# A change to a kernel

A Trainium2 kernel in Tile. Each change is traced through the code before it is run; then its result is given, and at the end why.

## The inputs

From the reference program:

~~~python
D_MODEL = 1024
BATCH = 1
SEQ = 256
DEPTH = 1
D_MIX = D_MODEL
ATTN_HEADS = 8
HEAD_DIM = 64
D_ATTN = ATTN_HEADS * HEAD_DIM
CONV_GROUPS = 8
D_CONV = D_MIX - D_ATTN
CONV_WIDTH = 3
IDX_HEADS = 8
IDX_DIM = 64
MAX_TOPK = 256
Q_BLOCK = 128
PEER_HEADS = 8
PEER_KEYS = 128
PEER_EXPERTS = PEER_KEYS * PEER_KEYS
PEER_HALF = 128
PEER_QDIM = 2 * PEER_HALF
PEER_TOPK = 16
EPS = 1e-6
SPLITS = [D_ATTN, D_ATTN, D_ATTN, D_CONV, D_CONV, D_CONV, IDX_HEADS * IDX_DIM, IDX_DIM, IDX_HEADS]
D_IN = sum(SPLITS)
kernel_name = "hybrid_dsa_shortconv_peer_block"
_drawn_inputs = setup_inputs
def setup_inputs(seed: int = 0) -> dict:
    key = jax.random.key(seed)
    ks = jax.random.split(key, 20)
    f32 = jnp.float32
    nrm = lambda k, shape, s: jax.random.normal(k, shape, f32) * s
    return {
        "x": nrm(ks[0], (BATCH, SEQ, D_MODEL), 1.0),
        "c": nrm(ks[1], (BATCH, D_MODEL), 1.0),
        "norm1_w": 1.0 + nrm(ks[2], (D_MODEL,), 0.02),
        "norm2_w": 1.0 + nrm(ks[3], (D_MODEL,), 0.02),
        "w_ada": nrm(ks[4], (D_MODEL, 6 * D_MODEL), D_MODEL ** -0.5),
        "b_ada": nrm(ks[5], (6 * D_MODEL,), 0.02),
        "w_in": nrm(ks[6], (D_MODEL, D_IN), D_MODEL ** -0.5),
        "q_norm_w": 1.0 + nrm(ks[7], (HEAD_DIM,), 0.02),
        "k_norm_w": 1.0 + nrm(ks[8], (HEAD_DIM,), 0.02),
        "conv_w": nrm(ks[9], (CONV_WIDTH, D_CONV), CONV_WIDTH ** -0.5),
        "conv_b": nrm(ks[10], (D_CONV,), 0.01),
        "attn_out_norm_w": 1.0 + nrm(ks[11], (D_ATTN,), 0.02),
        "conv_out_norm_w": 1.0 + nrm(ks[12], (D_CONV,), 0.02),
        "w_out": nrm(ks[13], (D_MIX, D_MODEL), D_MIX ** -0.5),
        "peer_wq": nrm(ks[14], (D_MODEL, PEER_HEADS * PEER_QDIM), D_MODEL ** -0.5),
        "peer_subkeys": nrm(ks[15], (PEER_HEADS, 2, PEER_KEYS, PEER_HALF), PEER_HALF ** -0.5),
        "peer_u": nrm(ks[16], (PEER_EXPERTS, D_MODEL), D_MODEL ** -0.5),
        "peer_v": nrm(ks[17], (PEER_EXPERTS, D_MODEL), PEER_HEADS ** -0.5),
    }
def setup_inputs(seed=0):
    import zlib
    import numpy as np
    out = dict(_drawn_inputs(seed))
    spreads = {}
    factors = {'norm2_w': 10.736,
     'q_norm_w': 8.0,
     'k_norm_w': 8.0,
     'conv_b': 8.0,
     'attn_out_norm_w': 12.183,
     'conv_out_norm_w': 13.36}
    for name, (base, spread) in spreads.items():
        noise = np.random.default_rng([zlib.crc32(name.encode()), seed]).standard_normal(out[name].shape)
        drawn = base * np.exp(spread * noise) if base else spread * noise
        out[name] = __import__('jax').numpy.asarray(drawn.astype(out[name].dtype))
    for name, factor in factors.items():
        out[name] = (out[name] * factor).astype(out[name].dtype)
    return out
~~~

## The kernel

This version passes the check below. Parts that the changes do not touch are left out, as marked.

~~~python
from contextlib import ExitStack
import numpy as np
import concourse.bass as bass
import concourse.tile as tile
from concourse import mybir
F32 = mybir.dt.float32
F32R = mybir.dt.float32r
I32 = mybir.dt.int32
U32 = mybir.dt.uint32
AF = mybir.ActivationFunctionType
OP = mybir.AluOpType
AX = mybir.AxisListType
PSUM = bass.MemoryType.PSUM
D = 1024
L = 256
KD = D // 128
NT = L // 128
H = 8
HD = 64
EPS = 1e-6
NEG = -3.4028234663852886e38
HID = -1.0e30
IDX_TOPK = 64
IDX_SCALE = (64 ** -0.5) * (8 ** -0.5)
ATT_SCALE = HD ** -0.5
NJ = 128
PAIRS = [16 // (a + 1) for a in range(16)]
NC2 = sum(PAIRS)
GT = 4
AHEAD = 2
BUDGET = 1.4
J0 = 64
ADA_AFTER = {n: 1 for n in (1, 2, 3, 4, 6, 8, 10, 12, 14, 17, 18, 20, 21, 22, 24, 25, 26, 28,
                            29, 30, 31, 32, 33, 34)}
def layout(a):
# ... lines 36 to 42 left out
    cols = [b_ada[1], b_ada[0], a["norm1_w"], b_ada[4], b_ada[3], a["norm2_w"]]
# ... lines 44 to 47 left out
    iw = w[:, :, 3648:3656]
    def stat(z):
        n = z.shape[2] // 128
        return z.reshape(KD, 128, n, 128).transpose(2, 1, 0, 3)
# ... lines 52 to 58 left out
    o["qk_w"] = np.stack([np.tile(a["q_norm_w"], 2), np.tile(a["k_norm_w"], 2)], axis=1)
# ... lines 60 to 67 left out
def flat(ap):
    return ap.rearrange("p a b -> p (a b)")
def body(tc, i, out, dbg=None):
    nc = tc.nc
    ctx = ExitStack()
    def pool(name, bufs=1, **kw):
        return ctx.enter_context(tc.tile_pool(name=name, bufs=bufs, **kw))
    def dump(name, ap):
        if dbg is not None and name in dbg:
            nc.sync.dma_start(out=dbg[name], in_=ap)
# ... lines 78 to 82 left out
    p_mm = pool("p_mm", 2, space=PSUM)
    p_g = pool("p_g", 2, space=PSUM)
    raw_pools = [raws]
    turn = [0]
    def load(src):
        turn[0] += 1
        raw = raw_pools[turn[0] % len(raw_pools)].tile([128, D], F32, name="raw")
        nc.sync.dma_start(out=raw, in_=src)
        return raw
    def split(hi, lo, src):
        nc.scalar.copy(hi, src)
        nc.vector.tensor_tensor(lo, src, hi.bitcast(F32), op=OP.subtract)
    def mm3(ps, a, b, first, last):
        nc.tensor.matmul(ps, a[0], b[0], start=first, stop=False)
        nc.tensor.matmul(ps, a[0], b[1], start=False, stop=False)
        nc.tensor.matmul(ps, a[1], b[0], start=False, stop=last)
# ... lines 99 to 101 left out
    def pump(depth):
        while queue and len(loaded) < depth:
            src, use = queue.pop(0)
            loaded.append((load(src), use))
    def advance():
        pump(1)
        raw, use = loaded.pop(0)
        if use is not None:
            use(raw)
            return
        hi = his.tile([128, D], F32R, name="hi")
        lo = los.tile([128, D], F32R, name="lo")
        split(hi, lo, raw)
        ahead.append((hi, lo))
    def fill(n=AHEAD, depth=1):
        while (queue or loaded) and len(ahead) < n:
            pump(depth)
            advance()
        pump(depth)
    def take():
        fill(1)
        return ahead.pop(0)
    ct = keep.tile([128, KD], F32, name="ct")
    nc.sync.dma_start(out=ct, in_=i["ct"])
    ones = keep.tile([128, 128], F32, name="ones")
    nc.vector.memset(ones, 1.0)
    iota = keep.tile([128, 128], F32, name="iota")
    nc.gpsimd.iota(iota, pattern=[[1, 128]], base=0, channel_multiplier=0,
                   allow_small_or_imprecise_dtypes=True)
    ident = keep.tile([128, 128], F32, name="ident")
    nc.gpsimd.affine_select(out=ident, in_=ones, pattern=[[-1, 128]], compare_op=OP.is_equal,
                            fill=0.0, base=0, channel_multiplier=1)
    eps = keep.tile([128, 1], F32, name="eps")
    nc.vector.memset(eps, EPS)
    sc = keep.tile([128, KD], F32, name="sc")
    xs = keep.tile([128, NT, D], F32, name="xs")
    gate2 = keep.tile([128, D], F32, name="gate2")
    h2h = keep.tile([128, KD, L], F32R, name="h2h")
    h2l = keep.tile([128, KD, L], F32R, name="h2l")
    p1 = ExitStack()
    p1.enter_context(tc.manual_schedule())
    def pool1(name, bufs=1, **kw):
        return p1.enter_context(tc.tile_pool(name=name, bufs=bufs, **kw))
# ... lines 145 to 148 left out
    raw_pools.append(raws1)
    def rstd(dst, ssq, n):
        nc.scalar.activation(out=dst, in_=ssq, func=AF.Sqrt, scale=1.0 / n, bias=eps)
        nc.vector.reciprocal(dst, dst)
    first = [(m, k) for m in (1, 0) for k in range(KD)]
    held = {}
    def ada_load():
        if first:
            mk = first.pop(0)
            held[mk] = load(i["w_ada"][mk])
    ada_load()
    nc.scalar.activation(out=sc, in_=ct, func=AF.Silu)
    for tb in range(NT):
        nc.sync.dma_start(out=xs[:, tb], in_=i["x"][tb * 128:(tb + 1) * 128])
    for _ in range(4):
        ada_load()
    cols = a1.tile([128, 6, KD], F32, name="cols")
    nc.gpsimd.dma_start(out=cols, in_=i["cols"])
    gate1 = a1.tile([128, D], F32, name="gate1")
    nc.gpsimd.memset(gate1, 0.0)
    nc.gpsimd.dma_start(out=gate1[0:1], in_=i["b_gate"][0:1])
    nc.gpsimd.memset(gate2, 0.0)
    nc.gpsimd.dma_start(out=gate2[0:1], in_=i["b_gate"][1:2])
    qkw2 = a1.tile([128, 2], F32, name="qkw2")
    nc.gpsimd.dma_start(out=qkw2, in_=i["qk_w"])
    cw = a1.tile([128, 4, 5], F32, name="cw")
    nc.gpsimd.dma_start(out=cw, in_=i["conv"])
    aow = a1.tile([128, 512], F32, name="aow")
    nc.gpsimd.dma_start(out=aow, in_=i["aow"].broadcast_to([128, 512]))
    def ada_row(acc, k):
        def use(raw):
            nc.vector.scalar_tensor_tensor(acc, raw, sc[:, k:k + 1], acc, op0=OP.mult, op1=OP.add)
        return use
    def fold(col, acc, each=None):
        ps = p_g.tile([128, KD], F32, name="pg")
        for n in range(KD):
            nc.tensor.matmul(ps[:, n:n + 1], acc[:, n * 128:n * 128 + 128], ones[:, 0:1], start=True, stop=True)
        return lambda: nc.vector.tensor_tensor(col, ps, col, op=OP.add)
    def first_row(acc, k):
        def use(raw):
            nc.vector.tensor_scalar(acc, raw, sc[:, k:k + 1], None, op0=OP.mult)
        return use
    acc = [w1.tile([128, D], F32, name=f"acc{m}") for m in range(2)]
    def ada_use(acc, k):
        return (ada_row if k else first_row)(acc, k)
    def ada_scale(m):
        nc.vector.scalar_tensor_tensor(cols[:, m], cols[:, m], 1.0, cols[:, m + 2], op0=OP.add, op1=OP.mult)
    hb = [w1.tile([128, D], F32, name=f"hb{tb}") for tb in range(NT)]
    xr = a1.tile([128, NT], F32, name="xr")
    ss2 = a1.tile([128, NT, 2], F32, name="ss2")
    h1 = [a1.tile([128, KD, L], F32R, name=n) for n in ("h1h", "h1l")]
    e0 = ExitStack()
    hT = e0.enter_context(tc.tile_pool(name="a0", bufs=1)).tile([128, KD, L], F32, name="hT")
    def normed(tb):
        nc.vector.tensor_tensor(xr[:, tb:tb + 1], ss2[:, tb, 0:1], ss2[:, tb, 1:2], op=OP.add)
        rstd(xr[:, tb:tb + 1], xr[:, tb:tb + 1], D)
        for g in range(2):
            s = slice(g * 512, (g + 1) * 512)
            nc.vector.tensor_scalar(hb[tb][:, s], xs[:, tb, s], xr[:, tb:tb + 1], None, op0=OP.mult)
    def sumsq(tb, g):
        s = slice(g * 512, (g + 1) * 512)
        nc.scalar.activation(out=hb[tb][:, s], in_=xs[:, tb, s], func=AF.Square, accum_out=ss2[:, tb, g:g + 1])
    def transposed(tb, use=None):
        for g in range(2):
            pt = p_mm.tile([128, 4, 128], F32, name="mm")
            for k in range(4):
                c = (g * 4 + k) * 128
                nc.tensor.transpose(pt[:, k], hb[tb][:, c:c + 128], ident)
            if use is None:
                nc.scalar.copy(hT[:, g * 4:g * 4 + 4, tb * 128:tb * 128 + 128], pt)
            else:
                use(tb, g, pt)
    folds = []
    for n, (m, k) in enumerate([(m, k) for m in (1, 0) for k in range(KD)]):
        ada_use(acc[m], k)(held.pop((m, k)))
        ada_load()
        if k == KD - 1:
            folds.append(fold(cols[:, 1 - m], acc[m]))
        if n == 2:
            for tb in range(NT):
# ... lines 229 to 234 left out
    W = [(i["w_ik"][0].rearrange("p k c -> p (k c)"), None)]
    W += [(i["w_iq"][n].rearrange("p k c -> p (k c)"), None) for n in range(4)]
    W += [(i["w_kv"][0, u, kh].rearrange("p k c -> p (k c)"), None) for u in range(2) for kh in range(2)]
    W += [(i["w_q"][n].rearrange("p k c -> p (k c)"), None) for n in range(4)]
    W += [(i["w_kv"][1, u, kh].rearrange("p k c -> p (k c)"), None) for u in range(2) for kh in range(2)]
    W += [(i["w_c"][n, z].rearrange("p k c -> p (k c)"), None) for n in range(4) for z in range(3)]
    W += [(i["w_out"][n], None) for n in range(KD)]
    W += [(i["wq"][hp].rearrange("p k c -> p (k c)"), None) for hp in range(16)]
    W += [(i["pu"][j].rearrange("p k c -> p (k c)"), None) for j in range(NJ)]
    ada = [(i["w_ada"][2, k], ada_row(gate1, k)) for k in range(KD)]
    ada += [(i["w_ada"][m, k], ada_use(acc[m - 3], k)) for m in (4, 3) for k in range(KD)]
    for n, w in enumerate(W):
        queue.append(w)
        for _ in range(ADA_AFTER.get(n, 0)):
            queue.append(ada.pop(0))
    assert not ada
    for j in range(NJ):
        if j >= 16 and j % 8 == 0 and j < 80:
            k = (j - 16) // 8
            queue.append((i["w_ada"][5, k], ada_row(gate2, k)))
        queue.append((i["pv"][j], None))
    fill(2, 6)
    for f in folds:
        f()
    ada_scale(0)
    for k in range(KD):
        v = hT[:, k]
        if k % 2 == 0:
            nc.vector.tensor_scalar(v, v, cols[:, 0, k:k + 1], cols[:, 1, k:k + 1], op0=OP.mult, op1=OP.add)
        else:
            nc.scalar.activation(out=v, in_=v, func=AF.Identity, scale=cols[:, 0, k:k + 1],
                                 bias=cols[:, 1, k:k + 1])
        split(h1[0][:, k], h1[1][:, k], v)
    dump("h1h", h1[0].bitcast(F32))
    e0.close()
    wa = pool1("wa", 2)
    a2 = pool1("a2")
    iqT = a1.tile([128, 4, L], F32, name="iqT")
    ikT = a1.tile([128, L], F32, name="ikT")
    iwT = a1.tile([128, L], F32, name="iwT")
    iwt = a1.tile([128, NT, 8], F32, name="iwt")
    kn = a1.tile([128, NT, 512], F32, name="kn")
    vt = a1.tile([128, NT, 512], F32, name="vt")
    kT = a1.tile([128, 4, L], F32, name="kT")
    qT = a1.tile([128, 4, L], F32, name="qT")
    ssk = a1.tile([128, NT, H], F32, name="ssk")
    rk = a1.tile([128, NT, H], F32, name="rk")
    rq = a1.tile([128, NT, H], F32, name="rq")
    qkw = a1.tile([128, 1], F32, name="qkw")
    nc.vector.tensor_scalar(qkw, qkw2[:, 0:1], qkw2[:, 1:2], ATT_SCALE, op0=OP.mult, op1=OP.mult)
    blk = a1.tile([128, 2], F32, name="blk")
    nc.vector.memset(blk, 0.0)
    nc.vector.memset(blk[0:64, 0:1], 1.0)
    nc.vector.memset(blk[64:128, 1:2], 1.0)
    ymh = a1.tile([128, KD, L], F32R, name="ymh")
    yml = a1.tile([128, KD, L], F32R, name="yml")
    yc = a1.tile([128, 4, L], F32, name="yc")
    rc = a1.tile([128, L], F32, name="rc")
    SS = [128 * (tb + 1) for tb in range(NT)]
    TS = [slice(tb * 128, tb * 128 + 128) for tb in range(NT)]
    isc = [a1.tile([128, SS[tb]], F32, name=f"isc{tb}") for tb in range(NT)]
    mb = [a1.tile([128, SS[tb]], F32, name=f"mb{tb}") for tb in range(NT)]
    state = {}
    def four(k):
        pp = (p_g, p_mm)[(k // 2) % 2]
        return pp, ("pg", "mm")[(k // 2) % 2]
    def indexer():
        ps = p_mm.tile([128, NT, 8], F32, name="mm")
        for tb in range(NT):
            nc.tensor.matmul(ps[:, tb], iwT[64:72, TS[tb]], ident[64:72, 64:72], start=True, stop=True)
        nc.vector.tensor_scalar(iwt, ps, IDX_SCALE, None, op0=OP.mult)
        yield
        prev = []
        for hp in range(5):
            cur = []
            if hp < 4:
                n = 0
                for h in (2 * hp, 2 * hp + 1):
                    for tb in range(NT):
                        p = slice((h % 2) * 64, (h % 2) * 64 + 64)
                        pp, tag = four(n)
                        n += 1
                        sp = pp.tile([128, SS[tb]], F32, name=tag)
                        nc.tensor.matmul(sp, iqT[p, hp, TS[tb]], ikT[p, :SS[tb]], start=True, stop=True)
                        cur.append((h, tb, sp))
            nxt = []
            for h, tb, sp in cur:
                rl = wk.tile([128, SS[tb]], F32, name=f"rl{tb}")
                nc.scalar.activation(out=rl, in_=sp, func=AF.Relu)
                nxt.append((h, tb, rl))
            for h, tb, rl in prev:
                if h == 0:
                    nc.vector.tensor_scalar(isc[tb], rl, iwt[:, tb, h:h + 1], None, op0=OP.mult)
                else:
                    nc.vector.scalar_tensor_tensor(isc[tb], rl, iwt[:, tb, h:h + 1], isc[tb],
                                                   op0=OP.mult, op1=OP.add)
            prev = nxt
            yield
        for tb in range(NT):
            nc.gpsimd.affine_select(out=isc[tb], in_=isc[tb], pattern=[[-1, SS[tb]]], compare_op=OP.is_ge,
                                    fill=NEG, base=tb * 128, channel_multiplier=1)
        yield
        mx = [a1.tile([128, 8], F32, name=f"mx{tb}") for tb in range(NT)]
        work = [a1.tile([128, SS[tb]], F32, name=f"work{tb}") for tb in range(NT)]
        cur = isc
        for r in range(IDX_TOPK // 8):
            for tb in range(NT):
                nc.vector.max(out=mx[tb], in_=cur[tb])
            for tb in range(NT):
                nc.vector.match_replace(out=work[tb], in_to_replace=mx[tb], in_values=cur[tb], imm_value=NEG)
            cur = work
            if r % 3:
                yield
        for tb in range(NT):
            nc.vector.tensor_tensor(mb[tb], work[tb], isc[tb], op=OP.is_equal)
        for tb in range(NT):
            nc.vector.tensor_scalar(mb[tb], mb[tb], HID, None, op0=OP.mult)
        state["mask"] = True
        yield
    def norms():
        rstd(rk, ssk, HD)
        rstd(rq, state["pq"], HD)
        for tb in range(NT):
            kv = kn[:, tb].rearrange("p (h d) -> p h d", d=64)
            nc.vector.tensor_tensor(kv, kv, rk[:, tb, :, None].to_broadcast([128, H, HD]), op=OP.mult)
        yield
        for tb in range(NT):
            pt = p_mm.tile([128, 4, 128], F32, name="mm")
            for n in range(4):
                nc.tensor.transpose(pt[:, n], kn[:, tb, n * 128:n * 128 + 128], ident)
            nc.scalar.activation(out=kT[:, :, TS[tb]], in_=pt, func=AF.Copy, scale=qkw)
        yield
    mxs = a1.tile([128, NT, H], F32, name="mxs")
    rs = a1.tile([128, NT, H], F32, name="rs")
    ssa = a1.tile([128, NT], F32, name="ssa")
    ra = a1.tile([128, NT], F32, name="ra")
    nm = a1.tile([128, NT, H], F32, name="nm")
    yas = []
    def attend(tb):
        S, t = SS[tb], TS[tb]
        ml = a2.tile([128, H, S], F32, name=f"ml{tb}")
        for g in range(2):
            for n in range(4):
                h = g * 4 + n
                p = slice((h % 2) * 64, (h % 2) * 64 + 64)
                pp, tag = four(n)
                sp = pp.tile([128, S], F32, name=tag)
                nc.tensor.matmul(sp, qT[p, h // 2, t], kT[p, h // 2, :S], start=True, stop=True)
                nc.vector.tensor_tensor_reduce(out=ml[:, h], in0=sp, in1=mb[tb], scale=1.0, scalar=NEG,
                                               op0=OP.add, op1=OP.max, accum_out=mxs[:, tb, h:h + 1])
            yield
        nc.vector.scalar_tensor_tensor(nm[:, tb], mxs[:, tb], -1.0, rq[:, tb], op0=OP.mult, op1=OP.mult)
        for h in range(H):
            nc.scalar.activation(out=ml[:, h], in_=ml[:, h], func=AF.Exp, scale=rq[:, tb, h:h + 1],
                                 bias=nm[:, tb, h:h + 1], accum_out=rs[:, tb, h:h + 1])
            if h % 2:
                yield
        nc.vector.reciprocal(rs[:, tb], rs[:, tb])
        pts = []
        for g in range(2):
            for sb in range(tb + 1):
                pt = p_mm.tile([128, 4, 128], F32, name="mm")
                for n in range(4):
                    nc.tensor.transpose(pt[:, n], ml[:, g * 4 + n, sb * 128:sb * 128 + 128], ident)
                sT = wa.tile([128, 4, 128], F32, name=f"sT{tb}{sb}")
                nc.scalar.copy(sT, pt)
                pts.append(sT)
            yield
        po = p_g.tile([128, H, HD], F32, name="pg")
        for h in range(H):
            for sb in range(tb + 1):
                nc.tensor.matmul(po[:, h], pts[(h // 4) * (tb + 1) + sb][:, h % 4],
                                 vt[:, sb, h * 64:h * 64 + 64], start=sb == 0, stop=sb == tb)
        ya = wa.tile([128, H, HD], F32, name="ya")
        nc.vector.tensor_tensor(ya, po, rs[:, tb, :, None].to_broadcast([128, H, HD]), op=OP.mult)
        yield
        sq = wk.tile([128, 512], F32, name="sq")
        nc.scalar.activation(out=sq, in_=flat(ya), func=AF.Square, accum_out=ssa[:, tb:tb + 1])
        yas.append(ya)
        yield
    def attend_out():
        rstd(ra, ssa, 512)
        for tb in range(NT):
            nc.vector.scalar_tensor_tensor(flat(yas[tb]), flat(yas[tb]), ra[:, tb:tb + 1], aow,
                                           op0=OP.mult, op1=OP.mult)
        yield
        for tb in range(NT):
            pt = p_mm.tile([128, 4, 128], F32, name="mm")
            for n in range(4):
                nc.tensor.transpose(pt[:, n], flat(yas[tb])[:, n * 128:n * 128 + 128], ident)
            split(ymh[:, 0:4, TS[tb]], yml[:, 0:4, TS[tb]], pt)
        yield
    def ev_copy(dst):
        def f(ps):
            nc.scalar.copy(dst, ps[0])
        return f
    def ev_ik(ps):
        nc.scalar.copy(ikT[0:64], ps[0][0:64])
        nc.scalar.copy(ikT[64:128], ps[0][0:64])
        nc.scalar.copy(iwT[64:72], ps[0][64:72])
    def ev_k(u):
        def f(ps):
            for tb in range(NT):
                dst = kn[:, tb, u * 256:u * 256 + 256]
                nc.scalar.copy(dst, ps[tb])
                sq = wk.tile([128, 4, 64], F32, name="sq")
                nc.scalar.activation(out=flat(sq), in_=dst, func=AF.Square)
                nc.vector.tensor_reduce(out=ssk[:, tb, u * 4:u * 4 + 4], in_=sq, axis=AX.X, op=OP.add)
        return f
    def ev_v(u):
        def f(ps):
            for tb in range(NT):
                nc.scalar.copy(vt[:, tb, u * 256:u * 256 + 256], ps[tb])
        return f
    def ev_q(n):
        def f(ps):
            nc.scalar.copy(qT[:, n], ps[0])
            sq = wk.tile([128, L], F32, name="sq")
            nc.scalar.activation(out=sq, in_=ps[0], func=AF.Square)
            if n == 0:
                state["pq"] = p_acc.tile([128, NT, H], F32, name="acc")
            def stat():
                for tb in range(NT):
                    nc.tensor.matmul(state["pq"][:, tb, 2 * n:2 * n + 2], sq[:, TS[tb]], blk,
                                     start=True, stop=True)
            state["stat"] = stat
        return f
    def ev_cc(n):
        def f(ps):
            state["cc"] = wk.tile([128, L], F32, name="cc")
            nc.scalar.copy(state["cc"], ps[0])
            state["up"] = wk.tile([128, L + 2], F32, name="up")
            nc.gpsimd.memset(state["up"][:, 0:2], 0.0)
        return f
    def ev_cx(n):
        def f(ps):
            up = state["up"]
            nc.vector.tensor_tensor(up[:, 2:], ps[0], state["cc"], op=OP.mult)
            y = yc[:, n]
            nc.vector.tensor_scalar(y, up[:, 0:L], cw[:, n, 0:1], cw[:, n, 3:4], op0=OP.mult, op1=OP.add)
            for j in range(1, 3):
                nc.vector.scalar_tensor_tensor(y, up[:, j:j + L], cw[:, n, j:j + 1], y, op0=OP.mult, op1=OP.add)
        return f
    def ev_cb(n):
        def f(ps):
            y = yc[:, n]
            nc.vector.tensor_tensor(y, ps[0], y, op=OP.mult)
            sq = wk.tile([128, L], F32, name="sq")
            nc.scalar.activation(out=sq, in_=y, func=AF.Square)
            if n == 0:
                state["pss"] = p_acc.tile([128, L], F32, name="acc")
            def stat():
                nc.tensor.matmul(state["pss"], ones, sq, start=n == 0, stop=n == 3)
            state["stat"] = stat
        return f
    def mm_T(ps, w, half):
        for k in range(half * 4, half * 4 + 4):
            s = slice(k * 128, k * 128 + 128)
            mm3(ps[0], (w[0][:, s], w[1][:, s]), (h1[0][:, k], h1[1][:, k]), k == 0, k == KD - 1)
    def mm_kv(kh):
        def f(ps, w, half):
            for k4 in range(half * 2, half * 2 + 2):
                k = kh * 4 + k4
                s = slice(k4 * 256, k4 * 256 + 256)
                for tb in range(NT):
                    mm3(ps[tb], (h1[0][:, k, TS[tb]], h1[1][:, k, TS[tb]]), (w[0][:, s], w[1][:, s]),
                        k == 0, k == KD - 1)
        return f
    jobs = [(mm_T, 1, ev_ik)]
    jobs += [(mm_T, 1, ev_copy(iqT[:, n])) for n in range(4)]
    for u in range(2):
        jobs += [(mm_kv(0), 2, None), (mm_kv(1), 0, ev_k(u))]
    jobs += [(mm_T, 1, ev_q(n)) for n in range(4)]
    for u in range(2):
        jobs += [(mm_kv(0), 2, None), (mm_kv(1), 0, ev_v(u))]
    for n in range(4):
        jobs += [(mm_T, 1, ev_cc(n)), (mm_T, 1, ev_cx(n)), (mm_T, 1, ev_cb(n))]
    side = []
    starts = {5: indexer(), 14: norms()}
    pend = None
    ps = None
    mid = None
    late = []
    for n, (mm, banks, ev) in enumerate(jobs):
        if n in starts:
            side.append(starts[n])
        if state.pop("mask", False):
            late += [attend(0), attend(1)]
        w = take()
        fill(AHEAD, 6)
        if banks:
            ps = [p_acc.tile([128, 256], F32, name="acc") for _ in range(banks)]
        mm(ps, w, 0)
        stat = state.pop("stat", None)
        if stat is not None:
            stat()
        if late and next(late[0], 0) == 0:
            late.pop(0)
        mm(ps, w, 1)
        if pend is not None:
            pend()
        pend = (lambda ev=ev, ps=ps: ev(ps)) if ev is not None else None
        if len(late) > 1 and next(late[1], 0) == 0:
            late.pop(1)
        for z in list(side):
            if next(z, 0) == 0:
                side.remove(z)
    pend()
    def row_done(acc):
        for n in range(2):
            s = slice(n * 512, (n + 1) * 512)
            ps = p_mm.tile([128, 512], F32, name="mm")
            nc.tensor.matmul(ps, ones, acc[:, s], start=True, stop=True)
            nc.scalar.copy(acc[:, s], ps)
    def conv_out():
        rstd(rc, state["pss"], 512)
        for n in range(4):
            y = yc[:, n]
            nc.vector.tensor_tensor(y, y, rc, op=OP.mult)
            nc.scalar.activation(out=ymh[:, 4 + n], in_=y, func=AF.Copy, scale=cw[:, n, 4:5])
            nc.vector.scalar_tensor_tensor(yml[:, 4 + n], y, cw[:, n, 4:5], ymh[:, 4 + n].bitcast(F32),
                                           op0=OP.mult, op1=OP.subtract)
    state.pop("stat")()
    while late:
        for z in list(late):
            if next(z, 0) == 0:
                late.remove(z)
    for _ in attend_out():
        pass
    conv_out()
    row_done(gate1)
    po = [[p_acc.tile([128, 512], F32, name="acc") for _ in range(2)] for _ in range(NT)]
    def out_proj(n, tb, w, ds=(0, 1)):
        k = n
        t = TS[tb]
        for d in ds:
            s = slice(d * 512, d * 512 + 512)
            mm3(po[tb][d], (ymh[:, k, t], yml[:, k, t]), (w[0][:, s], w[1][:, s]), n == 0, n == KD - 1)
    ws = {}
    for n in range(KD):
        ws[n] = take()
        fill(min(AHEAD, KD - 1 - n), 6)
        if n < KD - 2:
            for tb in range(NT):
                out_proj(n, tb, ws[n])
    dump("ymh", ymh.bitcast(F32))
    def after(tb):
        for d in range(2):
            s = slice(d * 512, d * 512 + 512)
            tmp = wa.tile([128, 512], F32, name="tmp", tag="ya")
            nc.vector.tensor_tensor(tmp, po[tb][d], gate1[:, s], op=OP.mult)
            nc.vector.tensor_tensor(xs[:, tb, s], xs[:, tb, s], tmp, op=OP.add)
            sumsq(tb, d)
    for m in (4, 3):
        fold(cols[:, 7 - m], acc[m - 3])()
    ada_scale(3)
    def second(tb, g, pt):
        v = wa.tile([128, 4, 128], F32, name="v", tag="sT00")
        for z in range(4):
            k = g * 4 + z
            if z % 2:
                nc.scalar.activation(out=v[:, z], in_=pt[:, z], func=AF.Identity, scale=cols[:, 3, k:k + 1],
                                     bias=cols[:, 4, k:k + 1])
            else:
                nc.vector.tensor_scalar(v[:, z], pt[:, z], cols[:, 3, k:k + 1], cols[:, 4, k:k + 1],
                                        op0=OP.mult, op1=OP.add)
        s = (slice(None), slice(g * 4, g * 4 + 4), TS[tb])
        split(h2h[s], h2l[s], v)
    for tb in range(NT):
        for d in range(2):
            for n in range(KD - 2, KD):
                out_proj(n, tb, ws[n], (d,))
        after(tb)
        if tb == 0:
            normed(tb)
    transposed(0, second)
    normed(1)
    transposed(1, second)
    dump("x1", xs)
    dump("h2h", h2h.bitcast(F32))
    raw_pools.pop()
    fill(AHEAD)
    p1.close()
    B0 = pool("B0").tile([128, NJ // 2, L], F32, name="B0")
    tr = pool("tr")
    gw = pool("gw", 2)
    Ti = tr.tile([128, L], F32, name="Ti")
    Tj = tr.tile([128, L], F32, name="Tj")
    Tg = tr.tile([128, L], F32, name="Tg")
    p2 = ExitStack()
    r1 = p2.enter_context(tc.tile_pool(name="r1", bufs=1))
    r2 = p2.enter_context(tc.tile_pool(name="r2", bufs=2))
    def retrieve():
        skT = r1.tile([128, 16, 128], F32, name="skT")
        nc.scalar.dma_start(out=skT, in_=i["sk"])
        v16 = [r1.tile([128, 16, 16], F32, name=f"v16{tb}") for tb in range(NT)]
        x16 = [r1.tile([128, 16, 16], U32, name=f"x16{tb}") for tb in range(NT)]
        def top16(items, tag):
# ... lines 633 to 637 left out
            for n, (c, v, x) in enumerate(items):
                w = r2.tile([128, c.shape[-1]], F32, name=f"{tag}{n}")
                nc.vector.match_replace(out=w, in_to_replace=v[:, 0:8], in_values=c, imm_value=NEG)
                ws.append(w)
            for w, (c, v, x) in zip(ws, items):
                nc.vector.max(out=v[:, 8:16], in_=w)
            for w, (c, v, x) in zip(ws, items):
                nc.vector.max_index(out=x[:, 8:16], in_max=v[:, 8:16], in_values=w)
        def stage1(hp, sg):
            top16([(sg[:, tb], v16[tb][:, hp], x16[tb][:, hp]) for tb in range(NT)], "wv")
        def scores(hp, pqT):
            ps = p_acc.tile([128, NT, 128], F32, name="acc")
            for tb in range(NT):
                nc.tensor.matmul(ps[:, tb], pqT[:, tb * 128:tb * 128 + 128], skT[:, hp], start=True, stop=True)
            sg = r2.tile([128, NT, 128], F32, name="sg", bufs=10)
            nc.scalar.copy(sg, ps)
            todo.append((hp, sg))
        todo = []
        prev = None
        for hp in range(16):
            w = take()
            fill()
            ps = p_mm.tile([128, L], F32, name="mm")
            for k in range(KD):
                s = slice(k * 128, k * 128 + 128)
                mm3(ps, (w[0][:, s], w[1][:, s]), (h2h[:, k], h2l[:, k]), k == 0, k == KD - 1)
                if k == 3 and prev is not None:
                    scores(hp - 1, prev)
            prev = r2.tile([128, L], F32, name="pqT")
            nc.scalar.copy(prev, ps)
            if hp > 2 and hp % 3:
                stage1(*todo.pop(0))
        scores(15, prev)
        yield 0
# ... lines 672 to 674 left out
        TB = range(NT)
        vv = [v16[tb].rearrange("p (h z) k -> p h z k", z=2) for tb in TB]
        xf = [r1.tile([128, 16, 16], F32, name=f"xf{tb}") for tb in TB]
        xv = [z.rearrange("p (h z) k -> p h z k", z=2) for z in xf]
        for tb in TB:
            nc.vector.tensor_copy(xf[tb], x16[tb])
        for tb in TB:
            nc.vector.tensor_scalar(xv[tb][:, :, 0], xv[tb][:, :, 0], 128.0, None, op0=OP.mult)
        yield 1.2
        cv = [r1.tile([128, H, NC2], F32, name=f"cv{tb}") for tb in TB]
        ce = [r1.tile([128, H, NC2], F32, name=f"ce{tb}") for tb in TB]
# ... lines 686 to 709 left out
        tv = [r1.tile([128, H, 16], F32, name=f"tv{tb}") for tb in TB]
        tx = [r1.tile([128, H, 16], U32, name=f"tx{tb}") for tb in TB]
# ... lines 712 to 714 left out
        tf = [r1.tile([128, H, 16], F32, name=f"tf{tb}") for tb in TB]
        gg = [r1.tile([128, H, 16], F32, name=f"gg{tb}") for tb in TB]
        gs = [r1.tile([128, H], F32, name=f"gs{tb}") for tb in TB]
        ef = [r1.tile([128, H, 16], F32, name=f"ef{tb}") for tb in TB]
        for tb in TB:
# ... lines 720 to 723 left out
        for tb in TB:
            for h in range(H):
                for k in range(16):
                    ju = r2.tile([128, NC2], F32, name="ju")
# ... lines 728 to 735 left out
            ei = r1.tile([128, 128], I32, name="ei")
            nc.vector.tensor_copy(ei, flat(ef[tb]))
            yield 0.8
            ih = r1.tile([128, 128], I32, name="ih")
            nc.vector.tensor_scalar(ih, ei, 7, None, op0=OP.arith_shift_right)
            nc.vector.tensor_scalar(ei, ei, 127, None, op0=OP.bitwise_and)
            fi = r1.tile([128, 2, 128], F32, name="fi")
            nc.vector.tensor_copy(fi[:, 0], ih)
            nc.vector.tensor_copy(fi[:, 1], ei)
            pt = p_acc.tile([128, 3, 128], F32, name="acc")
# ... lines 746 to 754 left out
    def Bj(j):
        return B0[:, j] if j < NJ // 2 else B1[:, j - NJ // 2]
    def u_tile(j, done):
        w = take()
        fill()
        ps = p_mm.tile([128, L], F32, name="mm")
# ... lines 761 to 766 left out
        if done > 0:
            ge = gw.tile([128, L], F32, name="ge")
            nc.scalar.activation(out=ge[:, :done], in_=ps[:, :done], func=AF.Gelu_apprx_tanh)
            nc.vector.tensor_tensor(b[:, :done], b[:, :done], ge[:, :done], op=OP.mult)
    def g_tile(g, j):
        ps = p_g.tile([128, GT, 128], F32, name="pg")
        oi = gw.tile([128, GT, 128], F32, name="oi")
        oj = gw.tile([128, GT, 128], F32, name="oj")
# ... lines 775 to 781 left out
        hb = NJ // 2
# ... lines 783 to 799 left out
    for _ in gen:
# ... lines 801 to 803 left out
    B1 = pool("B1").tile([128, NJ // 2, L], F32, name="B1")
# ... lines 805 to 811 left out
    po = [[p_acc.tile([128, 512], F32, name="acc") for _ in range(2)] for _ in range(NT)]
    for j in range(NJ):
        v = take()
        fill()
        wh = gw.tile([128, L], F32R, name="wh", tag="oi")
        wl = gw.tile([128, L], F32R, name="wl", tag="oj")
        split(wh, wl, Bj(j))
        for tb in range(NT):
# ... lines 820 to 825 left out
    for tb in range(NT):
        for d in range(2):
            s = slice(d * 512, d * 512 + 512)
            tmp = gw.tile([128, 512], F32, name="oj")
# ... lines 830 to 833 left out
def kernel(**inputs):
# ... lines 835 to 838 left out
    for name, a in layout({n: np.asarray(z) for n, z in inputs.items()}).items():
        arrays[f"in_{name}_dram"] = a
        ins[name] = nc.dram_tensor(f"in_{name}_dram", a.shape, mybir.dt.from_np(a.dtype),
                                   kind="ExternalInput").ap()
    out = nc.dram_tensor("out_0_dram", (L, D), F32, kind="ExternalOutput").ap()
# ... lines 844 to 848 left out
~~~

## The check

Each version is built for the chip and then run in the instruction-level simulator with its race detector on. The run must end, and the outputs must be finite and agree with the reference within bounds. A version can fail by a data race, a semaphore race, a deadlock, NaN or inf, wrong values, a read of memory that it has not written, or a refusal by the build. The simulator fills memory that was never written with NaN and refuses most reads of bytes that still belong to an earlier tile. Tile gives a tile its slot at its first write; tiles of one tag take their slots in the order in which the code first writes them, while other ready work may be reordered; a deadlock over slots is found when the kernel is built.

## Change 1, to the kernel above

~~~diff
--- before.py
+++ after.py
@@ -208,16 +208,13 @@
     def sumsq(tb, g):
         s = slice(g * 512, (g + 1) * 512)
         nc.scalar.activation(out=hb[tb][:, s], in_=xs[:, tb, s], func=AF.Square, accum_out=ss2[:, tb, g:g + 1])
-    def transposed(tb, use=None):
+    def transposed(tb):
         for g in range(2):
             pt = p_mm.tile([128, 4, 128], F32, name="mm")
             for k in range(4):
                 c = (g * 4 + k) * 128
                 nc.tensor.transpose(pt[:, k], hb[tb][:, c:c + 128], ident)
-            if use is None:
-                nc.scalar.copy(hT[:, g * 4:g * 4 + 4, tb * 128:tb * 128 + 128], pt)
-            else:
-                use(tb, g, pt)
+            nc.scalar.copy(hT[:, g * 4:g * 4 + 4, tb * 128:tb * 128 + 128], pt)
     folds = []
     for n, (m, k) in enumerate([(m, k) for m in (1, 0) for k in range(KD)]):
         ada_use(acc[m], k)(held.pop((m, k)))
@@ -236,9 +233,9 @@
     W += [(i["w_iq"][n].rearrange("p k c -> p (k c)"), None) for n in range(4)]
     W += [(i["w_kv"][0, u, kh].rearrange("p k c -> p (k c)"), None) for u in range(2) for kh in range(2)]
     W += [(i["w_q"][n].rearrange("p k c -> p (k c)"), None) for n in range(4)]
+    W += [(i["w_c"][n, z].rearrange("p k c -> p (k c)"), None) for n in range(4) for z in range(3)]
     W += [(i["w_kv"][1, u, kh].rearrange("p k c -> p (k c)"), None) for u in range(2) for kh in range(2)]
-    W += [(i["w_c"][n, z].rearrange("p k c -> p (k c)"), None) for n in range(4) for z in range(3)]
-    W += [(i["w_out"][n], None) for n in range(KD)]
+    W += [(i["w_out"][(n + 4) % KD], None) for n in range(KD)]
     W += [(i["wq"][hp].rearrange("p k c -> p (k c)"), None) for hp in range(16)]
     W += [(i["pu"][j].rearrange("p k c -> p (k c)"), None) for j in range(NJ)]
     ada = [(i["w_ada"][2, k], ada_row(gate1, k)) for k in range(KD)]
@@ -303,7 +300,7 @@
         for tb in range(NT):
             nc.tensor.matmul(ps[:, tb], iwT[64:72, TS[tb]], ident[64:72, 64:72], start=True, stop=True)
         nc.vector.tensor_scalar(iwt, ps, IDX_SCALE, None, op0=OP.mult)
-        yield
+        yield 1
         prev = []
         for hp in range(5):
             cur = []
@@ -329,11 +326,11 @@
                     nc.vector.scalar_tensor_tensor(isc[tb], rl, iwt[:, tb, h:h + 1], isc[tb],
                                                    op0=OP.mult, op1=OP.add)
             prev = nxt
-            yield
+            yield 1
         for tb in range(NT):
             nc.gpsimd.affine_select(out=isc[tb], in_=isc[tb], pattern=[[-1, SS[tb]]], compare_op=OP.is_ge,
                                     fill=NEG, base=tb * 128, channel_multiplier=1)
-        yield
+        yield 1
         mx = [a1.tile([128, 8], F32, name=f"mx{tb}") for tb in range(NT)]
         work = [a1.tile([128, SS[tb]], F32, name=f"work{tb}") for tb in range(NT)]
         cur = isc
@@ -344,26 +341,26 @@
                 nc.vector.match_replace(out=work[tb], in_to_replace=mx[tb], in_values=cur[tb], imm_value=NEG)
             cur = work
             if r % 3:
-                yield
+                yield 1
         for tb in range(NT):
             nc.vector.tensor_tensor(mb[tb], work[tb], isc[tb], op=OP.is_equal)
         for tb in range(NT):
             nc.vector.tensor_scalar(mb[tb], mb[tb], HID, None, op0=OP.mult)
         state["mask"] = True
-        yield
+        yield 1
     def norms():
         rstd(rk, ssk, HD)
         rstd(rq, state["pq"], HD)
         for tb in range(NT):
             kv = kn[:, tb].rearrange("p (h d) -> p h d", d=64)
             nc.vector.tensor_tensor(kv, kv, rk[:, tb, :, None].to_broadcast([128, H, HD]), op=OP.mult)
-        yield
+        yield 1
         for tb in range(NT):
             pt = p_mm.tile([128, 4, 128], F32, name="mm")
             for n in range(4):
                 nc.tensor.transpose(pt[:, n], kn[:, tb, n * 128:n * 128 + 128], ident)
             nc.scalar.activation(out=kT[:, :, TS[tb]], in_=pt, func=AF.Copy, scale=qkw)
-        yield
+        yield 1
     mxs = a1.tile([128, NT, H], F32, name="mxs")
     rs = a1.tile([128, NT, H], F32, name="rs")
     ssa = a1.tile([128, NT], F32, name="ssa")
@@ -382,13 +379,13 @@
                 nc.tensor.matmul(sp, qT[p, h // 2, t], kT[p, h // 2, :S], start=True, stop=True)
                 nc.vector.tensor_tensor_reduce(out=ml[:, h], in0=sp, in1=mb[tb], scale=1.0, scalar=NEG,
                                                op0=OP.add, op1=OP.max, accum_out=mxs[:, tb, h:h + 1])
-            yield
+            yield 1
         nc.vector.scalar_tensor_tensor(nm[:, tb], mxs[:, tb], -1.0, rq[:, tb], op0=OP.mult, op1=OP.mult)
         for h in range(H):
             nc.scalar.activation(out=ml[:, h], in_=ml[:, h], func=AF.Exp, scale=rq[:, tb, h:h + 1],
                                  bias=nm[:, tb, h:h + 1], accum_out=rs[:, tb, h:h + 1])
             if h % 2:
-                yield
+                yield 1
         nc.vector.reciprocal(rs[:, tb], rs[:, tb])
         pts = []
         for g in range(2):
@@ -399,7 +396,9 @@
                 sT = wa.tile([128, 4, 128], F32, name=f"sT{tb}{sb}")
                 nc.scalar.copy(sT, pt)
                 pts.append(sT)
-            yield
+            yield 1
+        while "v" not in state:
+            yield 1
         po = p_g.tile([128, H, HD], F32, name="pg")
         for h in range(H):
             for sb in range(tb + 1):
@@ -407,23 +406,38 @@
                                  vt[:, sb, h * 64:h * 64 + 64], start=sb == 0, stop=sb == tb)
         ya = wa.tile([128, H, HD], F32, name="ya")
         nc.vector.tensor_tensor(ya, po, rs[:, tb, :, None].to_broadcast([128, H, HD]), op=OP.mult)
-        yield
+        yield 1
         sq = wk.tile([128, 512], F32, name="sq")
         nc.scalar.activation(out=sq, in_=flat(ya), func=AF.Square, accum_out=ssa[:, tb:tb + 1])
         yas.append(ya)
-        yield
+        yield 1
     def attend_out():
         rstd(ra, ssa, 512)
         for tb in range(NT):
             nc.vector.scalar_tensor_tensor(flat(yas[tb]), flat(yas[tb]), ra[:, tb:tb + 1], aow,
                                            op0=OP.mult, op1=OP.mult)
-        yield
+        yield 1
         for tb in range(NT):
             pt = p_mm.tile([128, 4, 128], F32, name="mm")
             for n in range(4):
                 nc.tensor.transpose(pt[:, n], flat(yas[tb])[:, n * 128:n * 128 + 128], ident)
             split(ymh[:, 0:4, TS[tb]], yml[:, 0:4, TS[tb]], pt)
-        yield
+        yield 1
+    def conv_out():
+        yield 1
+        nc.scalar.activation(out=rc, in_=state["pss"], func=AF.Sqrt, scale=1.0 / 512, bias=eps)
+        nc.vector.reciprocal(rc, rc)
+        yield 1
+        for n in range(4):
+            y = yc[:, n]
+            nc.vector.tensor_tensor(y, y, rc, op=OP.mult)
+            nc.scalar.activation(out=ymh[:, 4 + n], in_=y, func=AF.Copy, scale=cw[:, n, 4:5])
+            if n % 2:
+                yield 1
+        for n in range(4):
+            nc.vector.scalar_tensor_tensor(yml[:, 4 + n], yc[:, n], cw[:, n, 4:5], ymh[:, 4 + n].bitcast(F32),
+                                           op0=OP.mult, op1=OP.subtract)
+        yield 1
     def ev_copy(dst):
         def f(ps):
             nc.scalar.copy(dst, ps[0])
@@ -505,21 +519,24 @@
     for u in range(2):
         jobs += [(mm_kv(0), 2, None), (mm_kv(1), 0, ev_k(u))]
     jobs += [(mm_T, 1, ev_q(n)) for n in range(4)]
+    for n in range(4):
+        jobs += [(mm_T, 1, ev_cc(n)), (mm_T, 1, ev_cx(n)), (mm_T, 1, ev_cb(n))]
     for u in range(2):
         jobs += [(mm_kv(0), 2, None), (mm_kv(1), 0, ev_v(u))]
-    for n in range(4):
-        jobs += [(mm_T, 1, ev_cc(n)), (mm_T, 1, ev_cx(n)), (mm_T, 1, ev_cb(n))]
     side = []
-    starts = {5: indexer(), 14: norms()}
+    starts = {5: indexer(), 14: norms(), 25: conv_out()}
     pend = None
     ps = None
     mid = None
-    late = []
+    late = {}
+    def step(tb):
+        if tb in late and next(late[tb], 0) == 0:
+            late.pop(tb)
     for n, (mm, banks, ev) in enumerate(jobs):
         if n in starts:
             side.append(starts[n])
         if state.pop("mask", False):
-            late += [attend(0), attend(1)]
+            late[0], late[1] = attend(0), attend(1)
         w = take()
         fill(AHEAD, 6)
         if banks:
@@ -528,55 +545,48 @@
         stat = state.pop("stat", None)
         if stat is not None:
             stat()
-        if late and next(late[0], 0) == 0:
-            late.pop(0)
+        step(0)
         mm(ps, w, 1)
         if pend is not None:
             pend()
         pend = (lambda ev=ev, ps=ps: ev(ps)) if ev is not None else None
-        if len(late) > 1 and next(late[1], 0) == 0:
-            late.pop(1)
+        step(1)
         for z in list(side):
             if next(z, 0) == 0:
                 side.remove(z)
     pend()
+    state["v"] = True
+    for z in side:
+        for _ in z:
+            pass
     def row_done(acc):
         for n in range(2):
             s = slice(n * 512, (n + 1) * 512)
             ps = p_mm.tile([128, 512], F32, name="mm")
             nc.tensor.matmul(ps, ones, acc[:, s], start=True, stop=True)
             nc.scalar.copy(acc[:, s], ps)
-    def conv_out():
-        rstd(rc, state["pss"], 512)
-        for n in range(4):
-            y = yc[:, n]
-            nc.vector.tensor_tensor(y, y, rc, op=OP.mult)
-            nc.scalar.activation(out=ymh[:, 4 + n], in_=y, func=AF.Copy, scale=cw[:, n, 4:5])
-            nc.vector.scalar_tensor_tensor(yml[:, 4 + n], y, cw[:, n, 4:5], ymh[:, 4 + n].bitcast(F32),
-                                           op0=OP.mult, op1=OP.subtract)
-    state.pop("stat")()
-    while late:
-        for z in list(late):
-            if next(z, 0) == 0:
-                late.remove(z)
-    for _ in attend_out():
-        pass
-    conv_out()
-    row_done(gate1)
     po = [[p_acc.tile([128, 512], F32, name="acc") for _ in range(2)] for _ in range(NT)]
     def out_proj(n, tb, w, ds=(0, 1)):
-        k = n
+        k = (n + 4) % KD
         t = TS[tb]
         for d in ds:
             s = slice(d * 512, d * 512 + 512)
             mm3(po[tb][d], (ymh[:, k, t], yml[:, k, t]), (w[0][:, s], w[1][:, s]), n == 0, n == KD - 1)
     ws = {}
+    fin = None
     for n in range(KD):
         ws[n] = take()
         fill(min(AHEAD, KD - 1 - n), 6)
         if n < KD - 2:
             for tb in range(NT):
                 out_proj(n, tb, ws[n])
+                step(tb)
+        if n == 0:
+            row_done(gate1)
+        if not late and fin is None:
+            fin = attend_out()
+        if fin is not None:
+            next(fin, None)
     dump("ymh", ymh.bitcast(F32))
     def after(tb):
         for d in range(2):
@@ -588,18 +598,31 @@
     for m in (4, 3):
         fold(cols[:, 7 - m], acc[m - 3])()
     ada_scale(3)
-    def second(tb, g, pt):
-        v = wa.tile([128, 4, 128], F32, name="v", tag="sT00")
-        for z in range(4):
-            k = g * 4 + z
-            if z % 2:
-                nc.scalar.activation(out=v[:, z], in_=pt[:, z], func=AF.Identity, scale=cols[:, 3, k:k + 1],
-                                     bias=cols[:, 4, k:k + 1])
-            else:
-                nc.vector.tensor_scalar(v[:, z], pt[:, z], cols[:, 3, k:k + 1], cols[:, 4, k:k + 1],
-                                        op0=OP.mult, op1=OP.add)
-        s = (slice(None), slice(g * 4, g * 4 + 4), TS[tb])
-        split(h2h[s], h2l[s], v)
+    def second(tb):
+        vs = []
+        pts = []
+        for g in range(2):
+            pt = (p_mm, p_g)[g].tile([128, 4, 128], F32, name=("mm", "pg")[g])
+            for k in range(4):
+                c = (g * 4 + k) * 128
+                nc.tensor.transpose(pt[:, k], hb[tb][:, c:c + 128], ident)
+            pts.append(pt)
+        for g in (1, 0):
+            v = wa.tile([128, 4, 128], F32, name="v", tag="sT00")
+            for z in range(4):
+                k = g * 4 + z
+                if g:
+                    nc.scalar.activation(out=v[:, z], in_=pts[g][:, z], func=AF.Identity,
+                                         scale=cols[:, 3, k:k + 1], bias=cols[:, 4, k:k + 1])
+                else:
+                    nc.vector.tensor_scalar(v[:, z], pts[g][:, z], cols[:, 3, k:k + 1], cols[:, 4, k:k + 1],
+                                            op0=OP.mult, op1=OP.add)
+            vs.append((g, v))
+        yield 1
+        for g, v in reversed(vs):
+            s = (slice(None), slice(g * 4, g * 4 + 4), TS[tb])
+            split(h2h[s], h2l[s], v)
+        yield 1
     for tb in range(NT):
         for d in range(2):
             for n in range(KD - 2, KD):
@@ -607,9 +630,12 @@
         after(tb)
         if tb == 0:
             normed(tb)
-    transposed(0, second)
+    gens = [second(tb) for tb in range(NT)]
+    next(gens[0])
     normed(1)
-    transposed(1, second)
+    next(gens[0])
+    next(gens[1])
+    next(gens[1])
     dump("x1", xs)
     dump("h2h", h2h.bitcast(F32))
     raw_pools.pop()
~~~

### Trace

1. The diff by hunk.
 - `transposed` loses its `use` branch and keeps the `hT` copy.
 - `W` puts `w_c` ahead of `w_kv[1]`, and rotates `w_out` by 4.
 - Bare `yield` becomes `yield 1` in `indexer`, `norms`, `attend` and `attend_out`.
 - `attend` waits on `"v"` before its `po` (tag `pg`).
 - `conv_out` becomes a generator over `rc`, `yc`, `ymh`, `yml` and the `acc` tile `pss`.
 - `jobs` moves the conv jobs ahead of the v jobs, and `starts` gains 25.
 - `late` becomes a dict driven by `step`; `side` is drained after the loop.
 - The old `conv_out`, the final `state.pop("stat")()` and the drain of `late` go.
 - `out_proj` uses `k = (n + 4) % KD`; its loop now hosts attention's tail, `row_done(gate1)` and `attend_out`.
 - `second` becomes a generator using both `mm` and `pg`, with two `v` tiles per `tb`.

2. Do weights and jobs still pair? `W` now has 1 ik, 4 iq, 4 k, 4 q (indices 0–12), 12 conv (13–24), 4 v (25–28), then `w_out` at 29–36. `jobs` has the same order. Trip n of the projection takes `w_out[(n+4)%8]` and contracts `ymh[:, (n+4)%8]`, so both use 4,5,6,7,0,1,2,3. `start` stays at n=0 and `stop` at n=7. `ADA_AFTER` goes by position and its 24 entries are unchanged; the eight `gate1` rows follow positions 1 to 12, long before `row_done(gate1)`. This pairing holds.

3. Is `pq` complete when `norms` reads it? `ev_q(3)` belongs to job 12, runs as `pend` in trip 13, and its `stat()` runs in trip 14 after `mm(ps, w, 0)`. `norms` joins `side` at 14 and steps at the end of trip 14, after that matmul. Its `kT` copies come in trip 15. The `ssk` halves come from jobs 6 and 8, evacuated by trip 9. Closed by the position of `stat()`.

4. Is `pss` complete when `conv_out` reads it? The cb jobs are 15, 18, 21, 24. The last `ev_cb(3)` runs in trip 25, and its `stat` (stop) in trip 26 after the first half. `conv_out` starts at 25 and its first `next` hits the empty `yield 1`; the second, at the end of trip 26, issues the `Sqrt` on `state["pss"]`. Trip 27 does n=0,1, trip 28 does n=2,3. The drain `for _ in z` then writes all four `yml` slices. The dropped `state.pop("stat")()` has nothing left to run, since `ev_v` sets no stat. Tile tracks the PE-to-ACT dependence.

5. Can the `acc` slots deadlock? `po` holds four at once, while `p_mm` and `p_g` take four of the eight PSUM banks, so `p_acc` has four.
 - `pq` is first written in trip 11 and read for the last time at the end of trip 14; conv trips need two more slots at most.
 - `pss` is first written in trip 17, beside `ps16` and `ps17`. A middle trip, 20, holds `pss`, `ps19` and `ps20`.
 - Trip 25 is the tight one: `pss`, `ps24` (read by `pend` after both halves) and two for v, exactly four. `ps23` was evacuated in trip 24, so both v tiles find slots.
 - Trip 27 needs two beside the earlier v pair. `ps24` was freed in trip 25, and `pss` by the `Sqrt` issued at the end of trip 26, before trip 27's matmuls.
 - The projection's four come after the last `pend()` has issued `ev_v(1)`.
 
 A rotation bound to fixed slots would reach `pss` again at `ps21`. The language gives slots from a free pool, and the earlier version also held `pss` over more than four later `acc` tiles, so that objection falls.

6. Where does attention stand at each trip? `indexer` sets the mask on its thirteenth `next`: one, five, one, five inside the top-k loop (r = 1,2,4,5,7), one. Started at 5, that is trip 17. Both attends start in trip 18: scores 18–19, exps 20–23, transposes 24–25, then the `while` yields in 26–28. `state["v"]` is set after the final `pend()`, so `vt` is fully written before `po` reads it. Neither attend is pulled in a closed loop while `v` is absent, so the Python wait is finite.

7. Do attention's held tiles block anything? Each `sT` tag has two tiles per attend and `wa` has two bufs; no other tag user writes before `second`. `ya` has one per `tb`, and the next user, `tmp`, comes after the projection loop. `po` takes one `pg` slot per attend and is read by the `ya` multiply. `row_done` issues its copy after each `mm` matmul. The `sq` scratch of `attend` now comes after every conv `stat`, so it cannot fall between `ev_cb`'s square and its matmul.

8. Does `ymh[:, 0:4]` exist before its first read? Trip 0 of the projection issues `po` and `ya` for both attends. Trip 1 issues the `sq` sums and appends `yas` in order 0, 1. Trip 2 pops both, so `not late` is true and `attend_out` issues `ra` and the scaling. Trip 3 issues `out_proj(3)` with k=7, then the transposes and splits of both halves. Trip 4 reads k=0. Trips 0–3 read k=4–7, finished by the drain of `side`. Held-back trips 6 and 7 use k=2,3. The margin is one trip and it suffices, with Tile's semaphores carrying ACT/DVE to PE.

9. Does `second` read complete data and legal banks? `normed(0)` precedes `next(gens[0])`, which transposes `hb[0]` into an `mm` tile and a `pg` tile. ACT reads the `pg` one and DVE the `mm` one. The Trainium skill states that two engines on one bank and quadrant collide; these are different banks. Two `v` tiles fill the two `sT00` slots, all four z of each are written, and `next(gens[0])` splits them before `next(gens[1])` writes new ones. `normed(1)` precedes `gens[1]`'s transposes. `cols` 3 and 4 are folded, and `cols` 3 scaled, earlier. The generators stop at their last `yield 1`, with no statement after it. The first-norm calls to `transposed` are partly left out; the printed `hT` path is unchanged.

10. Are the operands legal and the space unchanged? The explicit `Sqrt` has the same PSUM input, scale and bias as `rstd`, with `rc` in SBUF. GpSimd gains no PSUM operand. No tag grows and no SBUF tile is added. `next(z, 0) == 0` is false for the yielded 1, so generators leave only when exhausted.

11. Forecast: no fault follows from the printed lines. The riskiest new accesses are the read of `ymh[:, 0]` in trip 4, closed by `next(fin, None)` issuing the split in trip 3, and the full `acc` pool in trip 25, closed by `ps23` being evacuated in trip 24. The version should pass, with remaining doubt in left-out pool sizes.

Verdict before the run: it passes the check (chance of passing: 91 in 100).

### Result

The version passed the check.

## Why change 1 passed

A near version read memory that it had not written, or went out of bounds:

~~~text
RuntimeError: Attempt to read data for sbuf tensor yml_313 (id: 72) accessed memory that's uninitialized
~~~

From that version to this one:

~~~diff
--- before.py
+++ after.py
@@ -557,4 +557,7 @@
     pend()
     state["v"] = True
+    for z in side:
+        for _ in z:
+            pass
     def row_done(acc):
         for n in range(2):
~~~

The place most easily broken is the tail of the `conv_out` generator. It now has five `yield 1` stops, and `side` advances it once per trip. It joins at trip 25 of 29 jobs (0 to 28), so the loop gives it four advances: the empty first stop at 25, the `Sqrt` and reciprocal at 26, n=0,1 at 27, n=2,3 at 28. The `nc.vector.scalar_tensor_tensor(yml[:, 4 + n], ...)` writes stand behind a fifth advance, which only the drain `for z in side:` / `for _ in z:` supplies.

The near version lacks exactly those three lines. By the code it leaves `ymh[:, 4:8]` written and `yml[:, 4:8]` unwritten, and its message names `yml_313` as uninitialized. The read is likely the first projection trip, where `k = (n + 4) % KD` is 4 and `mm3` uses `a[1]`, that is `yml[:, 4, t]`; the message does not name the instruction.

The rule comes from the code: a generator's instructions exist only if it is advanced past them. The message shows the consequence. In the earlier kernel `conv_out()` was a plain call, so it always ran to its end. The near version on a chip is not run.

The trace in hindsight. Step 4 decided it: it counted the advances from trip 25 to 28 and found that "The drain `for _ in z` then writes all four `yml` slices". Step 8 used this for trips 0 to 3. Step 11 ranked `ymh[:, 0]` and the `acc` pool as riskiest, though the near version broke at `yml`. 

The four `acc` slots in step 5 rest on the left-out `p_acc` declaration, inferred from eight banks less four. The pass settles that no slot deadlock arose in the build and that attention's tail finishes in time in the simulator.

To carry over. When a plain call becomes a generator advanced once per loop trip, count its yields against the trips left after it joins, and find the line that drains the remainder before its outputs are first read.
